# A change to a kernel

A Trainium2 kernel in raw Bass. Each change is traced through the code before it is run; then its result is given, and at the end why.

## The inputs

From the reference program:

~~~python
D_MODEL = 1024
BATCH = 1
SEQ = 256
DEPTH = 2
GRID_W = 64
CTX_LEN = 256
N_SUB = 3
D_FF = 2816
NA_HEADS = 8
NA_HEAD_DIM = 64
NA_KH = 8
NA_KW = 16
ML_HEADS = 4
ML_HEAD_DIM = 128
ML_CHUNK = 128
ROPE_THETA = 10000.0
SG_CHUNK = 128
SG_WIDTH = 2048
SG_GROUPS = 8
NA_WIDTH = NA_HEADS * NA_HEAD_DIM
ML_WIDTH = ML_HEADS * ML_HEAD_DIM
MIX_WIDTH = NA_WIDTH + ML_WIDTH
N_GATES = 4 * ML_HEADS
P_EVEN = 3 * NA_WIDTH + 4 * ML_WIDTH + N_GATES
SPLITS = (NA_WIDTH, 2 * NA_WIDTH, 3 * NA_WIDTH, 3 * NA_WIDTH + ML_WIDTH, 3 * NA_WIDTH + 2 * ML_WIDTH,
          3 * NA_WIDTH + 3 * ML_WIDTH, 3 * NA_WIDTH + 4 * ML_WIDTH)
N_EVEN = (DEPTH + 1) // 2
N_ODD = DEPTH // 2
EPS = 1e-6
HEAD_DIM = 64
BLOCK = 128
A_HEADS = 8
A_KV_HEADS = 2
WINDOW = 128
B_HEADS = 8
FOX_BIAS_INIT = 3.0
C_HEADS = 8
IDX_HEADS = 4
IDX_DIM = 64
DSA_TOPK_MAX = 256
D_HEADS = 8
MLA_Q_RANK = 256
MLA_KV_RANK = 128
MLA_NOPE = 64
MLA_ROPE = 32
MLA_V = 64
N_EXPERTS = 16
N_GROUPS = 4
TOPK_GROUPS = 1
def setup_inputs(seed=0):
    out = dict(first_inputs(seed))
    for name, value in second_inputs(seed + 1).items():
        if name != "x":
            out[name + "_2"] = value
    return out
def setup_inputs(seed=0):
    import zlib
    import numpy as np
    out = dict(_drawn_inputs(seed))
    spreads = {}
    factors = {'na_rpb': 8.0,
     'ml_head_g': 4.599,
     'sg_ln_g': 4.643,
     'sg_ln_b': 8.0,
     'even_b_f_2': 64.0,
     'even_sinks_2': 5.742,
     'odd_q_norm_2': 8.0,
     'odd_kv_norm_2': 8.0}
    for name, (base, spread) in spreads.items():
        noise = np.random.default_rng([zlib.crc32(name.encode()), seed]).standard_normal(out[name].shape)
        drawn = base * np.exp(spread * noise) if base else spread * noise
        out[name] = jnp.asarray(drawn.astype(out[name].dtype))
    for name, factor in factors.items():
        out[name] = (out[name] * factor).astype(out[name].dtype)
    return out
~~~

## The kernel

This version passes the check below. Parts that the changes do not touch are left out, as marked.

~~~python
from contextlib import ExitStack, nullcontext
import numpy as np
import concourse.bass as bass
from concourse import mybir
F32 = mybir.dt.float32
F32R = mybir.dt.float32r
I32 = mybir.dt.int32
ALU = mybir.AluOpType
ACT = mybir.ActivationFunctionType
AX = mybir.AxisListType
P = 128
D = 1024
KC = 8
T = 256
# ... lines 15 to 23 left out
class Signal:
    def __init__(self, sem, step=1):
        self.sem, self.step, self.count, self.at = sem, step, 0, {}
    def __call__(self, *key):
        self.count += self.step
        self.at[key] = self.count
        return self.sem, self.step
    def mark(self, *key):
        self.at[key] = self.count
# ... lines 33 to 35 left out
    def then_inc(self, sem, n):
        return self
# ... lines 38 to 49 left out
class Lane:
    def __init__(self, e):
        self.e, self.heard, self.counting = e, {}, isinstance(e, Counting)
    def wait_ge(self, signal, *key):
        n = signal.count if not key else signal.at.get(key, 0) if self.counting else signal.at[key]
        if self.heard.get(signal, 0) < n:
            self.heard[signal] = n
            self.e.wait_ge(signal.sem, n)
# ... lines 58 to 74 left out
def program(nc, dram):
    ctx = ExitStack()
    def signal(name, step=1):
        return Signal(ctx.enter_context(nc.semaphore(name)), step)
    def sb(where, name, shape, dt=F32):
        return where.enter_context(nc.sbuf_tensor(name, shape, dt))
    result = signal("s_result")
    act_out = signal("s_act_out")
    dve_out = signal("s_dve_out")
    pool_out = signal("s_pool_out")
# ... lines 85 to 93 left out
    banks = [ctx.enter_context(nc.psum_tensor(f"bank{i}", [P, 512], F32)) for i in range(8)]
    bank_of = {}
# ... lines 96 to 98 left out
    X = sb(ctx, "X", [P, KC, 2 * T])
# ... lines 100 to 108 left out
    ones = sb(ctx, "ones", [P, P])
# ... lines 110 to 154 left out
    with ExitStack() as mx:
# ... lines 156 to 168 left out
        with ExitStack() as ph:
# ... lines 170 to 173 left out
            ml.cs = const(ph, "mlcs", [P, 2, T])
# ... lines 175 to 204 left out
    with ExitStack() as ph:
# ... lines 206 to 216 left out
        sg.one = sb(ph, "sgone", [P, P], F32R)
# ... lines 218 to 242 left out
    moes = []
    def moe_room(l):
        q = Room()
        moes.append(q)
        with ExitStack() as ph:
# ... lines 248 to 252 left out
            q.gs = sb(ph, f"gs{l}", [P, 4, 8])
            q.top = sb(ph, f"top{l}", [P, 2, 8])
            q.sm = sb(ph, f"sm{l}", [P, 8, 2])
            q.tri = const(ph, f"tri{l}", [P, P], dram["tri"])
            q.iota = const(ph, f"iota{l}", [P, T], dram["iota"].partition_broadcast(P))
            q.rank = sb(ph, f"rank{l}", [P, 2, 4])
            q.most = sb(ph, f"most{l}", [1, 1])
            q.flag = sb(ph, f"flag{l}", [1, 1], I32)
# ... lines 261 to 266 left out
            q.H = sb(ph, f"mH{l}", [P, 2, 512])
            q.s = sb(ph, f"ms{l}", [P, 2, 512])
            q.HH = sb(ph, f"HH{l}", [P, 2, 4, T], F32R)
            q.HL = sb(ph, f"HL{l}", [P, 2, 4, T], F32R)
            q.wg = sb(ph, f"wg{l}", [P, KC, 16])
            q.wb = sb(ph, f"wb{l}", [P, KC, 16])
            q.st = sb(ph, f"mst{l}", [P, 2, 3, 6])
# ... lines 274 to 279 stand in the diff
    od = Room()
    with ExitStack() as mx:
        od.Y = sb(mx, "Y3", [P, 2, D])
        od.qc = sb(mx, "o_qc", [P, 8, T])
        od.kc = sb(mx, "o_kc", [P, T])
        od.qi = sb(mx, "o_qi", [P, 4, T])
        od.ki = sb(mx, "o_ki", [P, T])
# ... lines 287 to 311 left out
    od.qz, od.qr = X[:, :, T:2 * T], od.cq[:, 0:2, :]
# ... lines 313 to 343 left out
    def tensor_program(e):
# ... lines 345 to 348 left out
        def mm(out, lhsT, rhs, start, stop):
            return e.matmul(out, lhsT, rhs, start=start, stop=stop, skip_group_check=True)
        def claim(b, key, by, *drained):
            if b in st.drain:
                w.wait_ge(*st.drain[b])
            st.drain[b] = (by, *drained)
            bank_of[key] = b
            return banks[b]
        def bank(key, by, *drained):
# ... lines 358 to 360 left out
            return claim((st.turn - 1) % 8, key, by, *drained)
        def fill(n, cols=T):
# ... lines 363 to 367 left out
            w.wait_ge(dve_out, "ones")
            out = banks[b][:, 0:cols].rearrange("p (a b) -> p a b", b=P)
            for _ in range(n):
                mm(out, ones[:], ones[:].unsqueeze(1).to_broadcast([P, cols // P, P]), True, True)
# ... lines 372 to 411 left out
        def square_sum(nm, n, k):
            if k == 0:
                st.ssq = bank(("ssq", nm), dve_out, "mean", nm)
                st.kept.add(bank_of["ssq", nm])
                w.wait_ge(dve_out, "ones")
            deep = sq4 if n == T else sq
            w.wait_ge(act_out, "square", nm, k)
            mm(st.ssq[:, 0:n], ones[:], deep[:, k % (1024 // n), :], k == 0, k == KC - 1).then_inc(*result("ssq", nm, k))
        def last_square(nm):
            b = bank(("ssq", nm), dve_out, "mean", nm)
            w.wait_ge(dve_out, "run", nm, KC - 2)
            mm(b[:, 0:T], ones[:], sq4[:, (KC - 2) % 4, :], True, False)
            w.wait_ge(act_out, "square", nm, KC - 1)
            mm(b[:, 0:T], ones[:], sq4[:, (KC - 1) % 4, :], False, True).then_inc(*result("ssq", nm, KC - 1))
# ... lines 426 to 434 left out
        def token_square(nm, k):
            if k == 0:
                st.ssq = bank(("ssq", nm), dve_out, "mean", nm)
                st.kept.add(bank_of["ssq", nm])
                w.wait_ge(dve_out, "ones")
            w.wait_ge(act_out, "square", nm, k)
            for c in range(4):
                ins = mm(st.ssq[:, c:c + 1], sq[:, k % 2, P * c:P * c + P], ones[:, 0:1], k == 0 and c == 0, k == KC - 1)
# ... lines 443 to 445 left out
        def last_token_square(nm):
            b = bank(("ssq", nm), dve_out, "mean", nm)
            for k in (KC - 2, KC - 1):
                w.wait_ge(*((dve_out, "run", nm, k) if k < KC - 1 else (act_out, "square", nm, k)))
                for c in range(4):
                    ins = mm(b[:, c:c + 1], sq[:, k % 2, P * c:P * c + P], ones[:, 0:1], k == KC - 2 and c == 0, k == KC - 1)
            ins.then_inc(*result("ssq", nm, KC - 1))
        def token_roots(nm, by, *drained):
            b = bank(("roots", nm), by, *drained)
            w.wait_ge(dve_out, "diag", nm)
            mm(b[:], ones[:], rs[:], True, True).then_inc(*result("roots", nm))
        def first_mods():
            rows = [bank(("row", i), act_out, "held", i) for i in range(3)]
            for k in range(KC):
                w.wait_ge(first_in[k], 0)
                w.wait_ge(act_out, "silu c")
                for i, b in enumerate(rows):
# ... lines 463 to 470 left out
            for who in range(2):
                w.wait_ge(dve_out, "macc0", KC - 1, who)
                for m in range(4):
                    mm(b[:, 2 * (12 + m) + who:2 * (12 + m) + who + 1], acc0[:, who, P * m:P * m + P], ones[:, 0:1], True, True)
# ... lines 475 to 479 left out
        def first_pair(u, l, j, n, nw):
            pair = [bank(("fin", u, 0, 0), act_out, "silu", u, 0), bank(("fin", u, 0, 1), dve_out, "f", u, 0)]
            for k in range(KC):
                w.wait_ge(dve_out, *h_of(0, nw, k))
                for c, b in enumerate(pair):
# ... lines 485 to 487 left out
        def ffn(u, nm):
            f = ffns[u]
            l, j, n, nw = f.l, f.j, f.n, len(f.terms)
            for half, nf in enumerate(f.parts):
# ... lines 492 to 517 left out
        def attention(name, units, a, logits, values, pv_banks):
            for u in range(len(units) + 4):
                if u < len(units):
                    kd, qb, h = units[u]
                    b = claim(u % 2, ("logit", name, u), act_out, "exp", name, u)
                    logits(u, kd, qb, h, b).then_inc(*result("logit", name, u))
                v = u - 2
                if 0 <= v < len(units):
                    kd, qb, h = units[v]
                    b = claim(2 + v % 2, ("turned", name, v), act_out, "ET", name, v)
# ... lines 528 to 532 left out
                if 0 <= v:
                    kd, qb, h = units[v]
                    b = banks[pv_banks[v // 8 % len(pv_banks)]]
                    if v % 8 == 0:
                        claim(pv_banks[v // 8 % len(pv_banks)], ("pv", name, v // 8), dve_out, "y", name, v // 8)
# ... lines 538 to 554 left out
        def out_banks(out):
            for d in range(0, 6, 2):
                claim(5 + d // 2, (out, d), dve_out, out, d + 1)
# ... lines 558 to 585 left out
        def sum_of(i, *x):
            b = bank(("sum", i), dve_out, "centred", i)
            w.wait_ge(dve_out, "run x", i, KC - 3)
            mm(b[:, 0:T], ones[:], sq4[:, (KC - 3) % 2, :], True, False)
            for k in (KC - 2, KC - 1):
                w.wait_ge(dve_out, *x, k)
                ins = mm(b[:, 0:T], ones[:], X[:, k, 0:T], False, k == KC - 1)
            ins.then_inc(*result("sum", i))
        def layer_norm(i):
            square_sums(7 + i, T)
# ... lines 596 to 601 stand in the diff
                for s_ in range(2):
                    claim((5 if d == 4 else 0) + s_, ("xt", l, s_, i), act_out, "xt", l, s_, i)
            w.wait_ge(dve_out, f"wo{l}", d)
# ... lines 605 to 626 stand in the diff
            bs = [bank(("naq", m), dve_out, "naq", m) for m in range(4)]
            for k in range(KC):
                w.wait_ge(dve_out, *h_of(1, 1, k))
                for m, b in enumerate(bs):
                    wmm(("min", m, k), b[:, 0:T], hh[:, k, 0:T], hl[:, k, 0:T], k == 0, k == KC - 1, "naq", m)
            st.kept.remove(bank_of["roots", 1])
            project_tok("min", 8, 512, 4, h, act_out, "nav")
            def logits(u, kd, qb, hd, b):
                w.wait_ge(dve_out, "nak", hd // 2)
                w.wait_ge(pool_out, "na zero")
# ... lines 637 to 664 left out
            for d in range(2):
                for ch in range(4):
                    for kind, R in enumerate((ml.CR, ml.AR, ml.ER)[0:3 if ch < 2 else 2]):
# ... lines 668 to 688 left out
            w.wait_ge(dve_out, "va ones")
# ... lines 690 to 697 left out
            for n, u in enumerate(pairs):
# ... lines 699 to 750 left out
        def gating_mixer():
# ... lines 752 to 762 left out
            def gating(m):
# ... lines 764 to 767 left out
                w.wait_ge(act_out, "sg one")
                w.wait_ge(dve_out, "sg bias")
                for t, first in ((sg.bh, True), (sg.bl, False)):
                    mm(b[:, 0:T].rearrange("p (q t) -> p q t", q=2), sg.one[:], t[:, P * g:P * g + P].unsqueeze(1).to_broadcast([P, 2, P]),
# ... lines 772 to 804 left out
        def even_mixer():
            def h(k):
                return ("zl", 6, k)
            def logits(u, kd, qb, hd, b):
                n = P * (qb + 1)
                if kd == "sw":
                    w.wait_ge(pool_out, "ev zero")
# ... lines 812 to 862 left out
            for d in range(6):
                part(d, where(d), 0, 4)
                attend(1)
                if d == 4:
                    turned(2, claim(3, ("turn", "ev", 2), dve_out, "turn l", "ev", 2))
# ... lines 868 to 871 left out
            ends = [claim(d - 6, ("wo0", d), dve_out, "wo0", d)[:, 0:T] for d in (6, 7)]
# ... lines 873 to 881 left out
            turned(3, bank(("turn", "ev", 3), dve_out, "turn l", "ev", 3))
            result.mark("even phase")
            part(7, ends[1], 4, 6)
            for d in range(KC):
                part(d, where(d) if d < 6 else ends[d - 6], 6, KC)
                if d == 1:
                    token_banks(0)
# ... lines 889 to 896 stand in the diff
                n = P * (qb + 1)
                for hd in range(4):
                    b = bank(("idx", qb, hd), act_out, "idx", qb, hd)
                    w.wait_ge(pool_out, "od zero")
                    w.wait_ge(act_out, "oqi", 1)
                    mm(b[:, 0:n], od.qi[:, hd, P * qb:P * qb + P], od.ki[:, 0:n], True, True).then_inc(*result("idx", qb, hd))
                    yield
# ... lines 904 to 908 left out
        def odd_mixer():
            def h(k):
                return ("sp", 8, k)
            def root_sum():
                b = bank(("ossq",), dve_out, "omean")
                for lo, n in ((0, 2), (2, 1)):
                    for k in range(lo, lo + n):
                        w.wait_ge(act_out, "osq", k)
                        ins = mm(b[:, P * lo:P * lo + T], ones[:], od.lsq[:, k, :], k == lo, k == lo + n - 1)
# ... lines 918 to 969 left out
            def logits(u, kd, qb, hd, b):
                n = P * (qb + 1)
                q = slice(P * qb, P * qb + P)
                if kd == "la":
                    w.wait_ge(act_out, "ukvk", hd // 2)
                    w.wait_ge(act_out, "uq", hd // 2)
                    w.wait_ge(pool_out, "qr placed")
# ... lines 977 to 1007 left out
            ends = [claim(d - 6, ("wo1", d), dve_out, "wo1", d)[:, 0:T] for d in (6, 7)]
# ... lines 1009 to 1016 left out
                turned(i, bank(("turn", "od", i), dve_out, "turn l", "od", i))
            result.mark("odd phase")
            part(7, ends[1], 6, 8)
            for d in range(KC):
                part(d, where(d) if d < 6 else ends[d - 6], 0, 4)
                if d == 1:
                    token_banks(1)
# ... lines 1024 to 1042 stand in the diff
                for d in ds:
                    b = claim(b0 + d % 2, ("scat", l, g, d), dve_out, "moe x", l, g, d)
                    w.wait_ge(act_out, "PT", l, g)
                    w.wait_ge(dve_out, "YL", l, g, d // 4)
                    for s_ in range(S):
                        o = slice(T * s_, T * s_ + T)
                        mm(b[:, 0:T], q.YH[:, s_, P * d:P * d + P], q.PT[:, o], s_ == 0, False)
                        ins = mm(b[:, 0:T], q.YL[:, s_, P * d:P * d + P], q.PT[:, o], False, s_ == S - 1)
                    ins.then_inc(*result("scat", l, g, d))
            def gather(g, n, ds):
                w.wait_ge(act_out, "xt", l, 1, 2)
                w.wait_ge(dve_out, "pm", l, g)
                for d in ds:
                    b = claim(d % 2, ("xe", l, g, d), act_out, "xe t", l, g, d)
# ... lines 1057 to 1059 left out
            def gates(g, n):
                b = claim(3, ("ge", l, g), dve_out, "ge", l, g)
# ... lines 1062 to 1066 left out
            def places(g, n):
                b = claim(2, ("pt", l, g), act_out, "PT", l, g)
# ... lines 1069 to 1072 left out
            def group(g, n):
# ... lines 1074 to 1080 left out
                def gate(x):
                    bs = (x % 2,) if S == 1 else (0, 1)
                    for b in bs:
                        claim(b, ("gate", l, g, x, b), act_out, "silu m", l, g, x)
                    product(x, 0, bs, "moe a", l, g, x)
                def up(x):
                    bs = (2, 3)[0:S]
                    for b in bs:
                        claim(b, ("up", l, g, x, b), dve_out, "mH", l, g, x)
                    product(x, 1, bs, "moe b", l, g, x)
                def turn_h(x):
                    bs = (3,) if S == 1 else (2, 3)
                    for b in bs:
                        claim(b, ("turn h", l, g, x, b), dve_out, "HL", l, g, x)
# ... lines 1095 to 1099 left out
                def down(x, *cs):
                    for c in cs:
                        for half in range(2):
                            bs = (4 + half, 6 + half)[0:S]
                            if x == 0 and c == 0:
                                for b in bs:
                                    claim(b, ("down", l, g, b), dve_out, "YL", l, g, half)
# ... lines 1107 to 1115 left out
                if g == 0:
                    b = claim(6, ("spread", l), act_out, "spread", l)
                    w.wait_ge(dve_out, "diag", 7 + 2 * l)
                    mm(b[:], ones[:], rs[:], True, True).then_inc(*result("spread", l))
# ... lines 1120 to 1133 left out
                result.mark("h read", "moe", l, g)
# ... lines 1135 to 1150 left out
            def groups(n):
# ... lines 1152 to 1166 left out
                sum_of(2 * l + 1, "moe x", l, 3)
                st.kept.difference_update((2, 3))
                result.mark("moe", l)
                layer_norm(2 * l + 1)
            w.wait_ge(dve_out, "flag", l)
            was = (result.count, dict(w.heard), dict(st.drain), st.tile, len(order), st.turn)
            with e.If(e.value_load(q.flag[0:1, 0:1], min_val=0, max_val=1) == 0):
                groups(P)
            now, heard = result.count, w.heard
            result.count, w.heard, st.drain, st.tile, st.turn = was[0], dict(was[1]), dict(was[2]), was[3], was[5]
# ... lines 1177 to 1179 left out
            assert result.count == now
# ... lines 1181 to 1193 left out
        moe(0)
        odd_mixer()
        moe(1)
        assert st.tile % TILES == 0, st.tile
    def scalar_program(e):
# ... lines 1199 to 1223 left out
        def sqrt_table(*key):
            w.wait_ge(dve_out, "ones")
            act(warm[:], ones[:, 0:1], ACT.Sqrt, key=("warm", *key))
        def square(nm, n, k, *x):
# ... lines 1228 to 1237 left out
            e.activation((sq4 if n == T else sq)[:, k % deep, :], X[:, k, 0:n], ACT.Square).then_inc(*act_out("square", nm, k))
# ... lines 1239 to 1244 left out
        def fold(nm, k, *x):
# ... lines 1246 to 1250 left out
            e.activation(hh[:, k, o:o + T], X[:, k, 0:T], ACT.Copy, scale=g[:, k:k + 1]).then_inc(*act_out("zh", nm, k))
# ... lines 1252 to 1282 left out
        def ffn(u, nm):
            f = ffns[u]
            n = f.n
            for half, nf in enumerate(f.parts):
# ... lines 1287 to 1350 left out
        def mixer0():
# ... lines 1352 to 1402 left out
            for h in range(4):
                w.wait_ge(result, "kt", h)
                act(X[:, h // 2::2, T + P * (h % 2):T + P * (h % 2) + P],
# ... lines 1406 to 1411 left out
            for kind, R in enumerate((ml.MR, ml.WR)):
                e.activation(hh[0:4, 4:8, P * kind:P * kind + P].rearrange("p (d c) t -> p d c t", d=2),
                             R[:, :, 0:T].rearrange("p d (c t) -> p d c t", c=2), ACT.Copy).then_inc(*act_out("row parts", kind))
            def scaled_keys(n, unit):
# ... lines 1416 to 1423 left out
                e.activation(ml.KS[:, n % 3, :], X[:, 2 * ch + h // 2, o:o + P], ACT.Copy,
                             scale=ml.CC[:, col + 4:col + 5]).then_inc(*act_out("ks", n))
            for n, unit in enumerate(pairs):
# ... lines 1427 to 1470 left out
        def gating_mixer():
# ... lines 1472 to 1482 left out
            for n in range(4):
                taken(4 * KC)
                w.wait_ge(result, "sgv", n)
                if n == 0:
                    w.wait_ge(const_in["sgbs"], 0)
                    w.wait_ge(pool_out, "sg zero")
                    e.activation(sg.bh[0:1, :], sg.bs[:], ACT.Copy).then_inc(*act_out("sg bias"))
                    e.activation(sg.one[0:1, :], ones[0:1, :], ACT.Copy).then_inc(*act_out("sg one"))
# ... lines 1491 to 1528 left out
        def scaled_parts(nm, bias, parts, h_free=()):
            for k in range(KC):
                if bias is not None:
                    w.wait_ge(dve_out, "scaled", nm, k)
                    e.activation(X[:, k, 0:T], X[:, k, 0:T], ACT.Identity, bias=bias[:, k:k + 1]).then_inc(*act_out("ln x", nm, k))
                if parts:
# ... lines 1535 to 1537 left out
                    e.activation(hh[:, k, 0:T], X[:, k, 0:T], ACT.Copy).then_inc(*act_out("sp", nm, k))
# ... lines 1539 to 1543 left out
        def even_mixer():
# ... lines 1545 to 1555 left out
            w.wait_ge(pool_out, "cum zero")
# ... lines 1557 to 1609 left out
        def odd_mixer():
            w.wait_ge(dve_out, "moe", 0)
            w.wait_ge(result, "moe", 0)
            def root():
                w.wait_ge(dve_out, "omean")
                e.activation(rs[:], rs[:], ACT.Sqrt).then_inc(*act_out("oroot"))
                w.wait_ge(dve_out, "ones")
                act(warm[:], ones[:, 0:1], ACT.Exp, key=("warm", "od"))
# ... lines 1618 to 1693 left out
        def moe(l, *before):
            q = moes[l]
# ... lines 1696 to 1702 left out
            e.activation(q.R[0][:], q.lg[:], ACT.Sigmoid).then_inc(*act_out("aff", l))
            w.wait_ge(dve_out, "mean rs", l)
            w.wait_ge(result, "xt", l, KC - 1)
            w.wait_ge(dve_out, "stats", l, 2)
            for i in range(3):
                d0, d1 = TOKEN_PIECES[i]
                for s_ in range(2):
                    e.activation(q.Xt[:, s_, P * d0:P * d1], banks[bank_of["xt", l, s_, i]][:, 0:P * (d1 - d0)], ACT.Identity,
                                 scale=q.rt[:, s_:s_ + 1], bias=q.rt[:, 2 + s_:3 + s_]).then_inc(*act_out("xt", l, s_, i))
            def gather(g, n, ds):
                w.wait_ge(result, "h read", *(("moe", l, g - 1) if g else ("wo0", "wo1")[l:l + 1]))
# ... lines 1714 to 1725 left out
            def group(g, n):
# ... lines 1727 to 1731 left out
                def gate(x):
                    taken(4 * KC)
                    w.wait_ge(result, "moe a", l, g, x)
# ... lines 1735 to 1787 left out
            w.wait_ge(dve_out, "flag", l)
            was = (act_out.count, slab_high.count, dict(w.heard), st.tile, st.split)
            with e.If(e.value_load(q.flag[0:1, 0:1], min_val=0, max_val=1) == 0):
                groups(P)
            now, heard = (act_out.count, slab_high.count), w.heard
            act_out.count, slab_high.count, w.heard, st.tile, st.split = was[0], was[1], dict(was[2]), was[3], was[4]
            with e.Else():
                groups(T)
            assert now == (act_out.count, slab_high.count)
# ... lines 1797 to 1816 left out
        moe(0, "even phase")
        act_out.mark("moe", 0)
        layer_norm(1, True, ["moe", 0, 3])
# ... lines 1820 to 1822 left out
        moe(1, "odd phase")
        layer_norm(3, False)
    def vector_program(e):
# ... lines 1826 to 1851 left out
        def behind():
            w.wait_ge(dve_out)
# ... lines 1854 to 1874 left out
        def inv_root(nm, n, scale, eps):
# ... lines 1876 to 1880 left out
            for i, o in enumerate(range(0, n, T)):
# ... lines 1882 to 1891 left out
        def first_mods():
            e.memset(ones[:], 1.0).then_inc(*dve_out("ones"))
# ... lines 1894 to 1907 left out
            for k in range(KC):
                w.wait_ge(x_in, 0)
                e.tensor_tensor(ffns[1].xr[:, k, :], X[:, k, :], rs[:], ALU.mult).then_inc(*dve_out("xr", k))
# ... lines 1911 to 1927 left out
        def fold(nm, k):
# ... lines 1929 to 1931 left out
            e.scalar_tensor_tensor(hl[:, k, o:o + T], X[:, k, 0:T], g[:, k:k + 1], hh[:, k, o:o + T].bitcast(F32), ALU.mult,
# ... lines 1933 to 1939 left out
        def run_x(i, k, *x):
# ... lines 1941 to 1943 left out
            e.tensor_tensor(sq4[:, k % 2, :], X[:, k, 0:T], X[:, 0, 0:T] if k == 1 else sq4[:, (k - 1) % 2, :],
                            ALU.add).then_inc(*dve_out("run x", i, k))
        def fold_root(nm):
            inv_root(nm, T, 1.0 / D, 1e-6)
            e.memset(rs[:, T:W1], 1.0).then_inc(*dve_out("root ones", nm))
# ... lines 1949 to 1968 left out
        def norm(nm, g, terms, n, tmp):
            w.wait_ge(const_in["ng"], 0)
            for wi, (row, _, scale) in enumerate(terms):
# ... lines 1972 to 1981 left out
            for u in range(U + 1):
                if u < U:
# ... lines 1984 to 1991 left out
                    e.scalar_tensor_tensor(tmp[:, u % 4, :], X[:, k, c], GV[:, wi, k:k + 1], r[:, c], ALU.mult,
# ... lines 1993 to 2000 left out
        def ffn(u, nm):
            f = ffns[u]
            n = f.n
            for half, nf in enumerate(f.parts):
# ... lines 2005 to 2034 left out
                if half == 0:
                    for wi, (r, q) in enumerate(f.terms):
# ... lines 2037 to 2040 left out
                for d in range(KC):
# ... lines 2042 to 2047 left out
                    for wi in range(len(f.terms)):
                        c = slice(T * wi, T * wi + T)
                        e.scalar_tensor_tensor(X[:, d, c], b[:, c], HG[:, wi, d:d + 1], X[:, d, c], ALU.mult,
# ... lines 2051 to 2058 left out
        def attention(name, units, a, mask, out):
            for u in range(len(units) + 4):
                if u < len(units):
# ... lines 2062 to 2066 left out
                    w.wait_ge(result, "logit", name, u)
# ... lines 2068 to 2096 left out
        def residual(name, d, scale=None, o=0):
# ... lines 2098 to 2100 left out
            if scale is None:
                e.scalar_tensor_tensor(X[:, d, 0:T], X[:, d, 0:T], ALPHA, b, ALU.mult, ALU.add).then_inc(*dve_out(name, d))
            else:
                e.scalar_tensor_tensor(X[:, d, 0:T], b, scale[:, d:d + 1], X[:, d, 0:T], ALU.mult,
                                       ALU.add).then_inc(*dve_out(name, d))
        def mixer0():
# ... lines 2107 to 2117 left out
            def mask(u, kd, qb, h, n):
                w.wait_ge(pool_out, "bias sum", u)
# ... lines 2120 to 2143 left out
            def rotate(name, src):
                w.wait_ge(const_in["mlcs"], 0)
                behind()
                for hp in range(2):
                    w.wait_ge(result, name, hp)
                    e.tensor_tensor(ml.r1[:, 2 * hp:2 * hp + 2, :], banks[bank_of[name, hp]][:].rearrange("p (h t) -> p h t", h=2),
                                    bc(ml.cs[:, 1, :], 2), ALU.mult).then_inc(*dve_out(name, hp))
                behind()
                e.tensor_tensor(src[:, :, 0:T], src[:, :, 0:T], bc(ml.cs[:, 0, :], 4), ALU.mult).then_inc(*dve_out(name, "cos"))
# ... lines 2153 to 2162 left out
            e.memset(ml.va[:, :, :, 128:129], 1.0).then_inc(*dve_out("va ones"))
# ... lines 2164 to 2216 left out
            for kind, R in enumerate((ml.MR, ml.WR)):
# ... lines 2218 to 2223 left out
            for n, unit in enumerate(pairs):
# ... lines 2225 to 2304 left out
        def gating_mixer():
# ... lines 2306 to 2321 left out
            def layer_norms():
# ... lines 2323 to 2327 left out
                e.tensor_reduce(sg.st[:, :, 6], sg.st[:, :, 0:4], AX.X, ALU.add).then_inc(*dve_out("v sum"))
# ... lines 2329 to 2382 left out
        def scaled_parts(nm, g, parts):
            for k in range(KC + 1):
                if k < KC:
                    w.wait_ge(dve_out, "rs", nm, 0)
                    e.scalar_tensor_tensor(X[:, k, 0:T], X[:, k, 0:T], g[:, k:k + 1], rs[:, 0:T], ALU.mult,
                                           ALU.mult).then_inc(*dve_out("scaled", nm, k))
                if k and parts:
                    w.wait_ge(act_out, "sp", nm, k - 1)
                    w.wait_ge(dve_out, "scaled", nm, k - 1)
                    e.tensor_tensor(hl[:, k - 1, 0:T], X[:, k - 1, 0:T], hh[:, k - 1, 0:T].bitcast(F32),
                                    ALU.subtract).then_inc(*dve_out("sp", nm, k - 1))
        def layer_norm(i, parts):
            b = banks[bank_of["sum", i]]
            w.wait_ge(result, "sum", i)
            for k in range(KC):
                e.scalar_tensor_tensor(X[:, k, 0:T], b[:, 0:T], -1.0 / D, X[:, k, 0:T], ALU.mult, ALU.add).then_inc(*dve_out("centred k", i, k))
# ... lines 2399 to 2402 left out
        def token_stats(l, before, *pieces):
            q = moes[l]
            w.wait_ge(act_out, before)
            w.wait_ge(result, before)
            for i in pieces:
                d0, d1 = TOKEN_PIECES[i]
                w.wait_ge(result, "xt", l, d1 - 1)
                for s_ in range(2):
                    e.bn_stats(q.st[:, s_, i, :], banks[bank_of["xt", l, s_, i]][:, 0:P * (d1 - d0)]).then_inc(*dve_out("stats", l, i))
        def even_mixer():
# ... lines 2413 to 2418 left out
            def scaled(k):
                e.scalar_tensor_tensor(X[:, k, 0:T], X[:, k, 0:T], ng[:, 6, k:k + 1], rs[:, 0:T], ALU.mult,
# ... lines 2421 to 2436 left out
            def evac_heads(key, m, dst, *heads):
                taken(KC)
                w.wait_ge(result, key, m)
                for i, hd in enumerate(heads):
# ... lines 2441 to 2443 left out
            def mask(u, kd, qb, h, n):
                w.wait_ge(pool_out, "mask", "ev", u)
# ... lines 2446 to 2500 left out
        def selection():
# ... lines 2502 to 2504 left out
            for qb in range(2):
# ... lines 2506 to 2538 left out
                e.tensor_reduce(od.cn[:, 0:1], wk, AX.X, ALU.add).then_inc(*dve_out("n gt", qb))
# ... lines 2540 to 2559 left out
        def odd_mixer():
            w.wait_ge(act_out, "moe", 0)
            w.wait_ge(result, "moe", 0)
# ... lines 2563 to 2617 left out
            def mask(u, kd, qb, h, n):
# ... lines 2619 to 2621 left out
                w.wait_ge(pool_out, "mask", "od", u)
# ... lines 2623 to 2655 left out
        def moe(l, *before):
            q = moes[l]
            aff, sl, m1, e1, e2, gt = q.R
            one = q.gs[:, 1, :].rearrange("p (q g) -> p q g", q=2)
            def step(ins, *key):
                ins.then_inc(*dve_out("moe", l, *key))
            w.wait_ge(act_out, *before)
            w.wait_ge(result, *before)
            nm = 7 + 2 * l
            behind()
            for s_ in range(2):
# ... lines 2667 to 2677 stand in the diff
                                       ALU.mult, ALU.add).then_inc(*dve_out("logit t", l, s_))
            w.wait_ge(act_out, "root", nm)
            e.reciprocal(q.rt[:, 0:2], q.rt[:, 0:2]).then_inc(*dve_out("rs", nm))
            behind()
            for s_ in range(2):
                e.scalar_tensor_tensor(q.lg[:, s_, :], q.lt[:, s_, :], q.rt[:, s_:s_ + 1], q.c16[:, 1, :], ALU.mult,
                                       ALU.add).then_inc(*dve_out("logits", l))
            e.scalar_tensor_tensor(q.rt[:, 2:4], q.mv[:, :, 0], -1.0, q.rt[:, 0:2], ALU.mult, ALU.mult).then_inc(*dve_out("mean rs", l))
            w.wait_ge(const_in[f"rb{l}"], 0)
            w.wait_ge(act_out, "aff", l)
            step(e.tensor_tensor(sl[:], aff[:], bc(q.rb[:], 2), ALU.add), "sel")
# ... lines 2689 to 2693 left out
            step(e.tensor_reduce(q.gs[:, 0, :], q.pr[:], AX.X, ALU.max), "best pair")
            g4 = [q.gs[:, i, :].rearrange("p (q g) -> p q g", q=2) for i in range(4)]
            src, dst, tmp = g4[0], g4[1], g4[2]
            behind()
            step(e.tensor_reduce(q.sm[:, 0, :], src, AX.X, ALU.max), "best group")
# ... lines 2699 to 2704 left out
            step(e.tensor_reduce(q.sm[:, 1, :], tmp, AX.X, ALU.max), "first")
# ... lines 2706 to 2708 left out
            step(e.tensor_scalar(q.gs[:, 3, :], q.gs[:, 1, :], 1.0, BIG, ALU.subtract, ALU.mult), "others")
            behind()
            step(e.tensor_tensor(m1[:].rearrange("p q (g x) -> p (q g) x", x=4), s4, q.gs[:, 3, :].unsqueeze(2).to_broadcast([P, 8, 4]),
                                 ALU.add), "m1")
            behind()
            for t in range(2):
                step(e.max(q.top[:, t, :], m1[:, t, :]), "top", t)
            behind()
            step(e.memset(q.top[:, :, 2:8], -4 * BIG), "two")
            behind()
# ... lines 2719 to 2731 stand in the diff
                    for t in range(2):
                        e.tensor_scalar(q.Pm[:, g, t, :], q.iota[:], q.rank[:, t, g:g + 1], one[:, t, g:g + 1],
                                        ALU.is_equal, ALU.mult).then_inc(*dve_out("pm", l, g))
            behind()
            places(0)
            behind()
            step(e.tensor_scalar(e1[:], e2[:], -3 * BIG, None, ALU.is_equal), "experts")
            behind()
            step(e.tensor_tensor(gt[:], e1[:], aff[:], ALU.mult), "weights")
            behind()
            step(e.tensor_reduce(q.sm[:, 2, :], gt[:], AX.X, ALU.add), "weight")
# ... lines 2743 to 2747 left out
            def scatter(g, b0, ds=range(KC)):
                for d in ds:
                    w.wait_ge(result, "scat", l, g, d)
                    if g:
                        w.wait_ge(dve_out, "moe x", l, g - 1, d)
                    else:
                        w.wait_ge(pool_out, "ln x", l, d)
                    e.scalar_tensor_tensor(X[:, d, 0:T], X[:, d, 0:T], ALPHA if g == 0 else 1.0, banks[b0 + d % 2][:, 0:T], ALU.mult,
                                           ALU.add).then_inc(*dve_out("moe x", l, g, d))
# ... lines 2757 to 2766 left out
            def group(g, n):
# ... lines 2768 to 2775 left out
                def up(x):
                    taken(4 * KC)
                    w.wait_ge(result, "moe b", l, g, x)
# ... lines 2779 to 2823 left out
            def groups(n):
# ... lines 2825 to 2830 left out
                for d in range(KC):
                    scatter(3, 2, (d,))
                    if 1 <= d <= KC - 3:
                        run_x(2 * l + 1, d, "moe x", l, 3)
                taken(2 * KC)
                dve_out.mark("moe", l)
                layer_norm(2 * l + 1, l == 0)
            was = (dve_out.count, slab_low.count, dict(w.heard), st.tile, st.split)
            with e.If(e.value_load(q.flag[0:1, 0:1], min_val=0, max_val=1) == 0):
                groups(P)
            now, heard = (dve_out.count, slab_low.count), w.heard
            dve_out.count, slab_low.count, w.heard, st.tile, st.split = was[0], was[1], dict(was[2]), was[3], was[4]
            with e.Else():
                groups(T)
            assert now == (dve_out.count, slab_low.count)
# ... lines 2846 to 2865 left out
        moe(0, "even phase")
# ... lines 2867 to 2869 left out
        moe(1, "odd phase")
    def pool_program(e):
# ... lines 2872 to 2879 left out
        def zero(t, *key):
            w.wait_ge(pool_out)
            e.memset(t, 0.0).then_inc(*pool_out(*key))
# ... lines 2883 to 2885 left out
        def slot(name, u):
            w.wait_ge(pool_out)
            if u >= 2:
                w.wait_ge(dve_out, "nm", name, u - 2)
        def sloped(name, a, u, dist):
# ... lines 2891 to 2893 left out
            e.tensor_scalar(a.mask[:, u % 2, 0:n], dist[:, qb, 0:n], -float(np.float32(2.0) ** np.float32(-(h + 1))), None,
                            ALU.mult).then_inc(*pool_out("mask", name, u))
# ... lines 2896 to 2910 left out
        pool_out.mark("na zero")
        zero(na.added[:, :, T:2 * T], "ctx bias")
        def bias(u):
            _, qb, h = NA[u]
            if u >= 2:
                w.wait_ge(pool_out, "bias sum", u - 2)
# ... lines 2917 to 2920 left out
        for u in range(16):
# ... lines 2922 to 2924 left out
            w.wait_ge(pool_out)
            e.tensor_tensor(na.added[:, u % 2, 0:T], na.bias[:, u % 2, :], na.mask[:, NA[u][1], :],
                            ALU.add).then_inc(*pool_out("bias sum", u))
# ... lines 2928 to 2941 left out
        zero(sg.one[:].bitcast(F32), "sg zero one")
# ... lines 2943 to 2952 left out
        pool_out.mark("ev zero")
# ... lines 2954 to 2958 left out
        for u in range(16, 32):
# ... lines 2960 to 2962 left out
            e.tensor_scalar(ev.a.mask[:, u % 2, 0:n], ev.cam[:, qb, 0:n], ev.cc[:, qb, h:h + 1], None,
                            ALU.add).then_inc(*pool_out("mask", "ev", u))
        for l, before in ((0, "even phase"), (1, "odd phase")):
            if l:
                phase("moe", 0)
# ... lines 2968 to 2973 left out
                pool_out.mark("od zero")
                w.wait_ge(dve_out, "done", "rot", "kr")
                w.wait_ge(pool_out)
                e.tensor_copy(od.kz[64:96], od.kr[64:96, :].unsqueeze(1).to_broadcast([32, 8, T])).then_inc(*pool_out("kr placed"))
                w.wait_ge(dve_out, "cos", "rot", "qr")
                for i in range(4):
                    r = slice(32 * i, 32 * i + 32)
                    w.wait_ge(pool_out)
                    e.tensor_tensor(od.qz[64:96, i::4, :], od.qr[r], od.rt[r], ALU.add).then_inc(*pool_out("qr placed"))
                w.wait_ge(dve_out, "dd")
                for u in range(16, 32):
                    sloped("od", od.a, u, od.dd)
            phase(before)
            for name in ("rw", "rb", "first", "tri", "iota"):
                load(f"{name}{l}")
            q = moes[l]
            w.wait_ge(const_in[f"rw{l}"], 0)
            w.wait_ge(const_in["lng"], 0)
# ... lines 2992 to 2997 stand in the diff
                w.wait_ge(pool_out)
                e.tensor_tensor(x, x, rs[:, 0:T], ALU.mult).then_inc(*pool_out("ln scaled", l, d))
                w.wait_ge(pool_out)
                e.tensor_tensor(x, x, rs[:, T:2 * T], ALU.add).then_inc(*pool_out("ln centred", l, d))
                w.wait_ge(pool_out)
                e.tensor_scalar(x, x, lng[:, 2 * l, d:d + 1], lng[:, 4 + 2 * l, d:d + 1], ALU.mult, ALU.add).then_inc(*pool_out("ln x", l, d))
    def sync_program(e):
        w = Lane(e)
        e.dma_start(cvec[:], dram["cvec"]).then_inc(*const_in["cvec"](0))
        for k in range(KC):
# ... lines 3008 to 3011 left out
            if k == 1:
                e.dma_start(X[:], dram["xT"]).then_inc(*x_in(0))
# ... lines 3014 to 3020 left out
        for k in range(0, KC, 2):
            w.wait_ge(act_out, "ln x", 10, k + 1)
            e.dma_start(dram["out"][:, k:k + 2, :], X[:, k:k + 2, 0:T]).then_inc(*out_sent[k // 2](0))
# ... lines 3024 to 3027 left out
    signals = [result, act_out, dve_out, pool_out, slab_high, slab_low, *raw_in, *mod_in, cb_in, cb_late, *first_in, *bias_in, x_in, *out_sent, *const_in.values()]
# ... lines 3029 to 3033 left out
    for s in signals:
        s.count = 0
# ... lines 3036 to 3054 left out
def shape_constants():
# ... lines 3056 to 3066 left out
    cs = np.zeros((P, 2, T), f)
    cs[:, 0] = np.repeat(co, 2, 0)
    cs[0::2, 1] = -si
    cs[1::2, 1] = si
    c["mlcs"] = cs
# ... lines 3072 to 3100 left out
    c["tri"] = np.triu(np.ones((P, P), f), 1)
# ... lines 3102 to 3139 left out
def stream(a, order):
# ... lines 3141 to 3184 left out
    for i, names in enumerate(order):
        for j, name in enumerate(names):
# ... lines 3187 to 3202 left out
~~~

## The check

Each version is built for the chip and then run in the instruction-level simulator with its race detector on. The run must end, and the outputs must be finite and agree with the reference within bounds. A version can fail by a data race, a semaphore race, a deadlock, NaN or inf, wrong values, a read of memory that it has not written, or a refusal by the build. The simulator fills memory that was never written with NaN and refuses most reads of bytes that still belong to an earlier tile.

## Change 1, to the kernel above

~~~diff
--- before.py
+++ after.py
@@ -274,6 +274,7 @@
             q.mv = sb(ph, f"mmv{l}", [P, 2, 2])
             q.rt = sb(ph, f"mrt{l}", [P, 4])
             q.c16 = sb(ph, f"c16{l}", [P, 2, 16])
+            q.cs = sb(ph, f"mcs{l}", [P, 2, 4, 16])
             q.lt = sb(ph, f"mlt{l}", [P, 2, 16])
             q.lg = sb(ph, f"mlg{l}", [P, 2, 16])
     moe_room(0)
@@ -596,6 +597,11 @@
         def token_banks(l):
             for s_ in range(2):
                 claim(2 + s_, ("xt", l, s_, 0), act_out, "xt", l, s_, 0)
+            claim(4, ("aff", l), dve_out, "logit t", l, 1)
+        def column_sums(l):
+            b = banks[bank_of["xt", l, 0, 1]]
+            w.wait_ge(pool_out, "column sums", l)
+            mm(b[:, T:T + 32].rearrange("p (a x) -> p a x", a=2), ones[:], moes[l].cs[:, :, 0, :], True, True).then_inc(*result("c16", l))
         def token_turn(l, d):
             i, o = token_piece(d)
             if d in (4, 6):
@@ -605,22 +611,17 @@
             for s_ in range(2):
                 ins = e.transpose(banks[bank_of["xt", l, s_, i]][:, o:o + P], X[:, d, P * s_:P * s_ + P], ident[:])
             ins.then_inc(*result("xt", l, d))
-        def token_logits(l):
-            q = moes[l]
-            b = claim(7, ("c16", l), dve_out, "c16", l)
-            w.wait_ge(pool_out, "wb", l)
-            for half, m in enumerate((q.wg, q.wb)):
-                for d in range(KC):
-                    ins = mm(b[:, 16 * half:16 * half + 16], ones[:], m[:, d, :], d == 0 and half == 0, d == KC - 1)
-            ins.then_inc(*result("c16", l))
-            token_turn(l, KC - 2)
-            b = claim(4, ("aff", l), dve_out, "logit t", l, 1)
-            for d in range(KC):
-                if d == KC - 2:
-                    token_turn(l, KC - 1)
-                for s_ in range(2):
-                    ins = mm(b[:, 16 * s_:16 * s_ + 16], X[:, d, P * s_:P * s_ + P], q.wg[:, d, :], d == 0 and s_ == 0, d == KC - 1)
-            ins.then_inc(*result("aff", l))
+        def token_logit(l, d):
+            b = banks[bank_of["aff", l]]
+            w.wait_ge(dve_out, f"wo{l}", d)
+            w.wait_ge(pool_out, "wg", l)
+            for s_ in range(2):
+                ins = mm(b[:, 16 * s_:16 * s_ + 16], X[:, d, P * s_:P * s_ + P], moes[l].wg[:, d, :], d == 0 and s_ == 0, d == KC - 1)
+            ins.then_inc(*result("aff", l, d))
+        def token_last(l):
+            for d in (KC - 2, KC - 1):
+                token_turn(l, d)
+                token_logit(l, d)
         def mixer0():
             def h(k):
                 return h_of(1, 2, k)
@@ -889,8 +890,12 @@
                 if d in (2, 4, 6):
                     token_turn(0, d - 2)
                     token_turn(0, d - 1)
+                    if d == 6:
+                        column_sums(0)
+                    for i in range(3) if d == 4 else range(3, 6) if d == 6 else ():
+                        token_logit(0, i)
             result.mark("h read", "wo0")
-            token_logits(0)
+            token_last(0)
             st.kept.difference_update((0, 1, 5, 6, 7))
         def selection():
             for qb in range(2):
@@ -1024,19 +1029,23 @@
                 if d in (2, 4, 6):
                     token_turn(1, d - 2)
                     token_turn(1, d - 1)
+                    if d == 6:
+                        column_sums(1)
+                    for i in range(3) if d == 4 else range(3, 6) if d == 6 else ():
+                        token_logit(1, i)
             result.mark("h read", "wo1")
-            token_logits(1)
+            token_last(1)
             st.kept.difference_update((0, 1, 5, 6, 7))
         def moe(l):
             q = moes[l]
             one = q.gs[:, 1, :].rearrange("p (q g) -> p q g", q=2)
-            b = claim(7, ("rank", l), dve_out, "flag", l)
+            b = claim(7, ("rank", l), dve_out, "moe", l, "rank")
             w.wait_ge(dve_out, "moe", l, "group")
             w.wait_ge(const_in[f"tri{l}"], 0)
-            mm(b[:, 8:12], ones[:], one[:, 0, :], True, False)
-            mm(b[:, 8:12], ones[:], one[:, 1, :], False, True)
-            mm(b[:, 0:4], q.tri[:], one[:, 0, :], True, True)
-            mm(b[:, 4:8], q.tri[:], one[:, 1, :], True, False)
+            c = claim(4, ("count", l), dve_out, "moe", l, "most")
+            mm(c[:, 0:4], ones[:], one[:, 0, :], True, False)
+            mm(c[:, 0:4], ones[:], one[:, 1, :], False, True).then_inc(*result("count", l))
+            mm(b[:, 0:8], q.tri[:], q.gs[:, 1, :], True, False)
             mm(b[:, 4:8], ones[:], one[:, 0, :], False, True).then_inc(*result("rank", l))
             def scatter(g, n, b0, ds=range(KC)):
                 S = n // P
@@ -2667,11 +2676,11 @@
                 step(e.bn_aggr(q.mv[:, s_, :], q.st[:, s_, :, :].rearrange("p a b -> p (a b)")), "mean and variance", s_)
             behind()
             e.tensor_scalar(q.rt[:, 0:2], q.mv[:, :, 1], 1e-5, None, ALU.add).then_inc(*dve_out("mean", nm))
-            c = banks[bank_of["c16", l]]
+            c = banks[bank_of["xt", l, 0, 1]]
             w.wait_ge(result, "c16", l)
-            e.tensor_scalar(q.c16[:, 0, :], c[:, 0:16], -1.0, None, ALU.mult).then_inc(*dve_out("c16", l))
-            e.tensor_copy(q.c16[:, 1, :], c[:, 16:32]).then_inc(*dve_out("c16", l))
-            w.wait_ge(result, "aff", l)
+            e.tensor_scalar(q.c16[:, 0, :], c[:, T:T + 16], -1.0, None, ALU.mult).then_inc(*dve_out("c16", l))
+            e.tensor_copy(q.c16[:, 1, :], c[:, T + 16:T + 32]).then_inc(*dve_out("c16", l))
+            w.wait_ge(result, "aff", l, KC - 1)
             behind()
             for s_ in range(2):
                 e.scalar_tensor_tensor(q.lt[:, s_, :], q.c16[:, 0, :], q.mv[:, s_, 0:1], banks[bank_of["aff", l]][:, 16 * s_:16 * s_ + 16],
@@ -2719,13 +2728,12 @@
             for t in range(2):
                 step(e.match_replace(e2[:, t, :], q.top[:, t, :], m1[:, t, :], -3 * BIG), "picked", t)
             b = banks[bank_of["rank", l]]
-            w.wait_ge(result, "rank", l)
-            behind()
-            step(e.tensor_copy(q.rank[:], b[:, 0:8].rearrange("p (q g) -> p q g", q=2)), "rank")
-            behind()
-            step(e.tensor_reduce(q.most[:], b[0:1, 8:12], AX.X, ALU.max), "most")
+            w.wait_ge(result, "count", l)
+            step(e.tensor_reduce(q.most[:], banks[bank_of["count", l]][0:1, 0:4], AX.X, ALU.max), "most")
             behind()
             e.tensor_scalar(q.flag[:], q.most[:], 128.0, None, ALU.is_gt).then_inc(*dve_out("flag", l))
+            w.wait_ge(result, "rank", l)
+            step(e.tensor_copy(q.rank[:], b[:, 0:8].rearrange("p (q g) -> p q g", q=2)), "rank")
             w.wait_ge(const_in[f"iota{l}"], 0)
             def places(*gs):
                 for g in gs:
@@ -2992,6 +3000,12 @@
             for m, i, key in ((q.wg, 2 * l, "wg"), (q.wb, 4 + 2 * l, "wb")):
                 w.wait_ge(pool_out)
                 e.tensor_tensor(m[:], q.rw[:], lng[:, i, :].unsqueeze(2).to_broadcast([P, KC, 16]), ALU.mult).then_inc(*pool_out(key, l))
+            for half, m in enumerate((q.wg, q.wb)):
+                w.wait_ge(pool_out)
+                e.tensor_tensor(q.cs[:, half, :, :], m[:, 0:4, :], m[:, 4:8, :], ALU.add).then_inc(*pool_out("column sums", l))
+            for n in (2, 1):
+                w.wait_ge(pool_out)
+                e.tensor_tensor(q.cs[:, :, 0:n, :], q.cs[:, :, 0:n, :], q.cs[:, :, n:2 * n, :], ALU.add).then_inc(*pool_out("column sums", l))
             w.wait_ge(act_out, "spread", l)
             for d in range(KC):
                 x = X[:, d, 0:T]
~~~

### Trace

1. Hunks in diff order.
   - `moe_room` gains `q.cs`, [P,2,4,16] fp32, 512 bytes per partition.
   - `token_banks` now also claims bank 4 for `("aff", l)`. New `column_sums` writes columns 256:288 of the bank that holds `("xt", l, 0, 1)`.
   - `token_logits` is split into `token_logit(l, d)` and `token_last(l)`, and the claim of bank 7 for `c16` goes.
   - Both wo loops call `column_sums` at d == 6, and `token_logit` at d == 4 and d == 6.
   - `moe` on TensorE: rank stays in bank 7 with drain `"moe", l, "rank"`, and count moves to bank 4 with drain `"moe", l, "most"`.
   - VectorE reads c16 from the new columns, waits `("aff", l, KC - 1)`, and makes most and flag before rank.
   - GpSimd adds four tensor adds into `q.cs`.

2. `q.cs`, writers and arithmetic. With half 0, `cs[:, 0] = wg[0:4] + wg[4:8]`; half 1 does the same with `wb`. For n = 2, `cs[0:2] += cs[2:4]`, and for n = 1, `cs[0:1] += cs[1:2]`. Slot 0 is then the sum over eight chunks, for both halves. Every add is preceded by `w.wait_ge(pool_out)`, so each add sees the previous one finished. All 4 slots are written before any is read. Both operands are SBUF tensors, which GpSimd may touch.

3. Which count does TensorE wait for? `pool_out("column sums", l)` is issued four times, and `at[key]` keeps the last. `Lane` uses `at.get(key, 0)` while counting and `at[key]` afterwards, so a counting pass fills the table. The value waited for is then the fourth add's, unless an unseen line clears the table. The removed wait on `"wb"` is covered, since these adds follow it.

4. Column sum matmul. Output `b[:, T:T + 32]` viewed as [P,2,16], moving operand `cs[:, :, 0, :]` as [P,2,16], stationary `ones`. Columns 256:272 hold the wg sums and 272:288 the wb sums. VectorE reads `c[:, T:T + 16]` times -1 and `c[:, T + 16:T + 32]`: same order as before. 288 of 512 columns fit the bank.

5. Does `start=True` hurt the transposes in that bank? `token_turn` at d == 4 claims banks 5 and 6, so the bank is 5. Piece 1 is chunks 4 and 5, columns 0:256. At loop d == 6, `token_turn(0, 4)` and `token_turn(0, 5)` both precede `column_sums(0)`. By the Trainium skill's page on PSUM, `first_mm` clears bits over the bank and leaves data. Nothing later accumulates on the transposes, so their values stay.

6. Who may touch bank 5 at the same time? `token_stats` waits `result, "xt", l, d1 - 1`, which for piece 1 is `("xt", l, 5)`, then runs `bn_stats` on columns 0:256 of bank 5. The new matmul comes after that increment. The same page says two engines in one bank and quadrant collide even at disjoint columns. So if VectorE starts piece 1 at once, nothing in these two lines keeps it from the matmul. If the call sits after the residual of d = 7, the wait on wo 7 orders it, because `part(7, ...)` follows `column_sums` in TensorE order and matmuls complete in order. The call sites of `token_stats` are left out. The bytes are disjoint; only the bank is shared. This remains an open risk.

7. Reuse of bank 5. Its drain is `act_out, "xt", l, 0, 1`. ScalarE issues that after `dve_out, "mean rs", l`, which VectorE issues after both c16 reads. The next claim of bank 5, by `down`, therefore also waits behind the c16 reads, and ScalarE does not meet VectorE there.

8. Bank 4 during the loop. `claim(4, ...)` happens at d == 1, behind whatever drained it last. `ends` use banks 0 and 1, `out_banks` 5 to 7, `xt` piece 0 banks 2 and 3; piece 2 takes 0 and 1 at `token_turn` d == 6. Bank 4 is free of these. The last rotating claim printed, `("turn", "ev", 3)`, is before the loop, and no `bank(...)` call is printed after d == 1 until `moe`.

9. Logit accumulation by hand. d = 0, s_ = 0 has start and clears the bank's bits; d = 0, s_ = 1 finds its columns clear and overwrites. Loop d == 4 does chunks 0, 1, 2; loop d == 6 does 3, 4, 5; `token_last` does 6 and 7. Each chunk occurs once, and stop comes at d = 7. Intermixed transposes and part matmuls go to other banks. Each waits `f"wo{l}", d`, so X is final. VectorE reads after `("aff", l, 7)`.

10. The columns 0:T of X, which the logits read, are rewritten by GpSimd only after `act_out, "spread", l`, which needs TensorE's spread matmul, issued after every logit. No write overtakes those reads.

11. Can the earlier waits deadlock? TensorE now waits for `"wg"` at loop d == 4 and for column sums at d == 6, while wo 7 still lies ahead. GpSimd reaches them after `phase(before)` and the loads. `result.mark("even phase")` lies before the loop. The `phase` body and any VectorE mark are left out; `token_stats` itself writes `q.st` behind only the scalar and tensor marks, which is consistent with the phase ending before the residuals. No cycle appears in the printed lines.

12. Rank and count. `one[:, q, g]` is `gs[:, 1, :]` in (q g) order, so `tri` against all 8 columns equals the two old matmuls. Then columns 4:8 add `ones` times `one[:, 0, :]`, with bits set by the first matmul: they accumulate. Count is in its own bank 4, started and closed by two matmuls. Its claim waits `"logit t", l, 1`, already past by `"group"`. Reading count while rank is in flight therefore touches different banks.

13. VectorE order. `"most"` reads bank 4, `behind()`, flag; then `result, "rank"` and the copy to `q.rank`. `places(0)` comes after a printed `behind()`, so `q.rank` is finished. The removed `behind()` lines guarded the rank copy and most, neither of which reads a preceding VectorE result. Flag now completes before rank is read, but bank 7's new drain is `"moe", l, "rank"`, which covers that read. Bank 4's drain `"most"` covers the count read before `down` reuses it.

14. Bank 7 lost its c16 claim. Its drain is then the out-bank one, `wo` 5, which is past when `moe` claims it.

15. Forecast. Arithmetic, accumulation and bank handover close. The riskiest new access is the matmul into bank 5 beside `bn_stats`, which is ordered only if piece 1 is read after the wo 7 residual; the second risk is the earlier wait on GpSimd. No printed line makes either fail. A pass is the likelier result, with a bank race as the main alternative.

Verdict before the run: it passes the check (chance of passing: 69 in 100).

### Result

The version passed the check. It also gave the right result on a Trainium2 chip.

## Why change 1 passed

A near version failed with a data race:

~~~text
PsumBankConflict: PSUM bank conflict (core 0): DVE READ(bank7) and the earlier PE WRITE(bank7) both use PSUM bank 7, partitions 0-31, and nothing orders them: the earlier instruction is PE instruction #9445 and engine DVE is only synchronized with PE instructions through #9443.
Prior Instruction I-21469 :  PE Matmult out=[dt.float32@bank7_set+4:[[512, 128], [1, 4]]] in=[dt.float32@gs0_set+8:[[32, 128], [1, 4]], dt.float32@ones_set:[[128, 128], [1, 128]]] start_tensor_calc=False stop_tensor_calc=True tile_size=(128, 128) tile_position=(0, 0)  update:S[s_result]++1
[cut]
~~~

From that version to this one:

~~~diff
--- before.py
+++ after.py
@@ -1043,6 +1043,7 @@
             w.wait_ge(dve_out, "moe", l, "group")
             w.wait_ge(const_in[f"tri{l}"], 0)
-            mm(b[:, 8:12], ones[:], one[:, 0, :], True, False)
-            mm(b[:, 8:12], ones[:], one[:, 1, :], False, True).then_inc(*result("count", l))
+            c = claim(4, ("count", l), dve_out, "moe", l, "most")
+            mm(c[:, 0:4], ones[:], one[:, 0, :], True, False)
+            mm(c[:, 0:4], ones[:], one[:, 1, :], False, True).then_inc(*result("count", l))
             mm(b[:, 0:8], q.tri[:], q.gs[:, 1, :], True, False)
             mm(b[:, 4:8], ones[:], one[:, 0, :], False, True).then_inc(*result("rank", l))
@@ -2729,5 +2730,5 @@
             b = banks[bank_of["rank", l]]
             w.wait_ge(result, "count", l)
-            step(e.tensor_reduce(q.most[:], b[0:1, 8:12], AX.X, ALU.max), "most")
+            step(e.tensor_reduce(q.most[:], banks[bank_of["count", l]][0:1, 0:4], AX.X, ALU.max), "most")
             behind()
             e.tensor_scalar(q.flag[:], q.most[:], 128.0, None, ALU.is_gt).then_inc(*dve_out("flag", l))
~~~

The change lets VectorE read the group counts before TensorE has finished the rank sums. That is safe only because the two now live in different banks. `c = claim(4, ("count", l), dve_out, "moe", l, "most")` puts the counts in bank 4, and VectorE reads `banks[bank_of["count", l]][0:1, 0:4]` after `w.wait_ge(result, "count", l)`. The two `tri`/`ones` matmuls that follow on TensorE write bank 7, which VectorE reads only after `w.wait_ge(result, "rank", l)`.

The near version kept the counts in bank 7, columns 8:12, with the same early wait. Its message shows DVE reading bank 7, synchronized with PE only through #9443, while #9445 writes columns 4:8 of that bank (`bank7_set+4`, stop flag set). That is the last rank matmul; the reader is likely the `"most"` reduce. The columns are disjoint, yet the Trainium skill's PSUM page counts by bank and quadrant, not by address.

The drains also hold: bank 4's earlier drain is `"logit t", l, 1`, passed before `"group"`, and its new drain `"most"` covers the count read before a later claim of bank 4.

The trace in hindsight. The forecast was right. Step 12 decided it: "Count is in its own bank 4"; step 13 adds that the rank reads wait for their own signal, and the drains.

Step 7's "The next claim of bank 5, by `down`" holds on the printed lines: `down` takes `(4 + half, 6 + half)[0:S]`, which includes bank 5 at half 1. No number fails on recount.

Step 6 rested on left-out call sites of `token_stats`; the pass settles that doubt for the simulator, and the chip run gave the right result. Steps 3 and 11 rested partly on the left-out counting pass and `phase`; the pass settles both for this build.

To carry over. When a change lets one engine read a PSUM result earlier than later matmuls of the same block, check that those matmuls write another bank or quadrant, since disjoint columns of one bank do not protect the read.
